# A change to a kernel

A Trainium2 kernel in Tile. Each change is traced through the code before it is run; then its result is given, and at the end why.

## The inputs

From the reference program:

~~~python
D_MODEL = 1024
BATCH = 1
SEQ = 2048
DEPTH = 1
PLE_DIM = 256
EXPAND = 2
D_MIX = EXPAND * D_MODEL
GLA_WIDTH = D_MIX // 2
GLA_HEADS = 4
GLA_KEY_WIDTH = GLA_WIDTH // 2
GLA_HEAD_K = GLA_KEY_WIDTH // GLA_HEADS
GLA_HEAD_V = GLA_WIDTH // GLA_HEADS
GLA_GATE_RANK = 16
GLA_GATE_NORMALIZER = 16.0
GLA_CHUNK = 64
SSD_WIDTH = D_MIX - GLA_WIDTH
SSD_HEAD_DIM = 64
SSD_HEADS = SSD_WIDTH // SSD_HEAD_DIM
SSD_GROUPS = 2
SSD_HEADS_PER_GROUP = SSD_HEADS // SSD_GROUPS
SSD_STATE = 128
SSD_CONV = 4
SSD_CHUNK = 64
SSD_CONV_DIM = SSD_WIDTH + 2 * SSD_GROUPS * SSD_STATE
EPS = 1e-6
SPLIT_SIZES = (GLA_KEY_WIDTH, GLA_KEY_WIDTH, GLA_WIDTH, GLA_WIDTH, GLA_GATE_RANK, SSD_WIDTH, SSD_CONV_DIM, SSD_HEADS)
D_IN_PROJ = sum(SPLIT_SIZES)
kernel_name = 'hymba_gla_ssd_hybrid_block'
_first_inputs = setup_inputs
_narrow_inputs = setup_inputs
~~~

The reference program's inputs, by name, type and shape:

~~~text
x: float32 [1, 2048, 1024]
p: float32 [1, 1, 2048, 256]
norm_w: float32 [1, 1024]
w_in: float32 [1, 1024, 5664]
gla_gate_up: float32 [1, 16, 512]
gla_gate_b: float32 [1, 512]
gla_norm_w: float32 [1, 256]
conv_w: float32 [1, 4, 1536]
conv_b: float32 [1, 1536]
dt_bias: float32 [1, 16]
a_log: float32 [1, 16]
d_skip: float32 [1, 16]
ssd_norm_w: float32 [1, 1024]
w_out: float32 [1, 2048, 1024]
w_pe: float32 [1, 256, 1024]
w_pe_gate: float32 [1, 1024, 1024]
pe_norm_w: float32 [1, 1024]
final_norm_w: float32 [1024]
~~~

## The kernel

This version passes the check below.

~~~python
from contextlib import ExitStack
import concourse.bass as bass
from concourse import mybir
from concourse._compat import with_exitstack
F32 = mybir.dt.float32
F32R = mybir.dt.float32r
BF16 = mybir.dt.bfloat16
I32 = mybir.dt.int32
AF = mybir.ActivationFunctionType
ALU = mybir.AluOpType
PSUM = bass.MemoryType.PSUM
DRAM = bass.MemoryType.DRAM
P = 128
D = 1024
KT = D // P
TB = 512
NT = TB // P
EPS = 1e-6
GH = 4
SCALE_K = P ** -0.5
C_NW, C_PW, C_FW, C_SW, C_GW, C_D, C_CW, C_CB, C_DTB, C_AL = 0, 8, 16, 24, 32, 34, 42, 90, 102, 118
C_N = 134
M_ID, M_TRI, M_ONE, M_N = 0, 128, 256, 384
SB = {"tmp": 4, "wraw": 2, "whi": 4, "wlo": 4, "rb": 1, "urb": 1, "v": 1, "amh": 1, "bc": 2, "sg": 1, "qm": 2, "km": 2, "kn": 1, "st": 2,
      "bt": 1, "ctl": 1, "xs": 1, "cb": 1, "bn": 1, "xd": 2, "xh": 1, "ec": 1, "em": 3, "sq": 1, "lrT": 1}
T_B, T_C, T_XS, T_Z, T_Q, T_K = 0, 2, 4, 12, 20, 24
@with_exitstack
def hybrid_kernel(ctx, tc, x_nat, x_t, p_t, w_t, w_n0, w_n, w_o, w_g, w_p, prm, gup, cst, out):
    nc = tc.nc
    mm = nc.tensor.matmul
    act = nc.scalar.activation
    tt = nc.vector.tensor_tensor
    stt = nc.vector.scalar_tensor_tensor
    NB = x_t.shape[0]
    const = ctx.enter_context(tc.tile_pool(name="const", bufs=1))
    state = ctx.enter_context(tc.tile_pool(name="state", bufs=1))
    big = ctx.enter_context(tc.tile_pool(name="big", bufs=1))
    wp = ctx.enter_context(tc.tile_pool(name="wp", bufs=2))
    sb = ctx.enter_context(tc.tile_pool(name="sb", bufs=2))
    sm = ctx.enter_context(tc.tile_pool(name="sm", bufs=2))
    psd = ctx.enter_context(tc.tile_pool(name="psd", bufs=4, space=PSUM))
    pss = ctx.enter_context(tc.tile_pool(name="pss", bufs=4, space=PSUM))
    dr = ctx.enter_context(tc.tile_pool(name="dr", bufs=2, space=DRAM))
    cf = const.tile([P, M_N], F32, name="cf")
    pr = const.tile([P, C_N], F32, name="pr")
    nc.sync.dma_start(out=pr, in_=prm)
    ht0 = big.tile([P, KT, TB], F32, name="ht", tag="ht")
    raw0 = wp.tile([P, 1152], F32, name="wraw", tag="wraw", bufs=SB["wraw"])
    nc.sync.dma_start(out=ht0[:, 0, :], in_=x_t[0, :, 0, :])
    nc.sync.dma_start(out=raw0[:, 0:576], in_=w_n0[0, :, 0:576])
    nc.sync.dma_start(out=ht0[:, 1, :], in_=x_t[0, :, 1, :])
    nc.sync.dma_start(out=ht0[:, 2, :], in_=x_t[0, :, 2, :])
    nc.sync.dma_start(out=raw0[:, 576:1152], in_=w_n0[0, :, 576:1152])
    nc.sync.dma_start(out=ht0[:, 3, :], in_=x_t[0, :, 3, :])
    ident = cf[:, M_ID:M_ID + P]
    tri = cf[:, M_TRI:M_TRI + P]
    ones = cf[:, M_ONE:M_ONE + P]
    rst = const.tile([P, TB], BF16, name="rst")
    maski = const.tile([P, P], I32, name="maski")
    eps1 = const.tile([P, 1], F32, name="eps1")
    nc.vector.memset(eps1, EPS)
    eps4 = const.tile([P, 1], F32, name="eps4")
    nc.vector.memset(eps4, 4.0 * EPS)
    aneg = const.tile([P, 16], F32, name="aneg")
    act(out=aneg[:, 0:1], in_=eps1, func=AF.Exp)
    hcw = const.tile([P, 60], F32, name="hcw")
    hgw = const.tile([P, 2], F32, name="hgw")
    gst = const.tile([P, 512], F32R, name="gst")
    def late_consts():
        nc.gpsimd.memset(rst, 1.0)
        nc.gpsimd.memset(rst.rearrange("p (a b) -> p a b", b=P)[:, :, 0:1], 0.0)
        nc.vector.tensor_copy(out=maski, in_=tri)
        nc.vector.tensor_scalar_mul(out=hcw, in0=pr[:, C_CW:C_CW + 60], scalar1=0.5)
        nc.vector.tensor_scalar_mul(out=hgw, in0=pr[:, C_GW:C_GW + 2], scalar1=0.5)
        graw = sb.tile([P, 512], F32, name="graw", tag="tmp", bufs=SB["tmp"])
        nc.sync.dma_start(out=graw, in_=gup)
        nc.scalar.copy(out=gst, in_=graw)
        for r in (32, 96):
            tt(out=gst[r:r + 32], in0=graw[r:r + 32], in1=gst[r:r + 32].bitcast(F32), op=ALU.subtract)
    def first_loads():
        for k in range(4, KT):
            nc.sync.dma_start(out=ht0[:, k, :], in_=x_t[0, :, k, :])
    halo = state.tile([P, 12, 3], F32, name="halo")
    gT = []
    for h in range(GH):
        t = state.tile([P, 256], F32, name=f"gT{h}")
        nc.gpsimd.memset(t, 0.0)
        gT.append(t)
    sS = []
    for g in range(2):
        t = state.tile([P, 512], F32, name=f"sS{g}")
        nc.gpsimd.memset(t, 0.0)
        sS.append(t)
    gD = []
    for h in range(GH):
        t = sm.tile([P, NT + 1], F32, name="gD", tag=f"gD{h}", bufs=2)
        nc.gpsimd.memset(t, 0.0)
        gD.append(t)
    LAST_TAGS = {KT - 4: ("qm", "km", "qm", "km"), KT - 3: ("em", "em", "em", "amh")}
    plan = []
    for b in range(NB):
        def natural(src):
            plan.extend((src[i], 1152 if src is w_n0 else 1024, None) for i in range(2))
        def tseq(lst, tags=None):
            plan.extend((s, 1024, tags) for s in lst)
        def oseq(q):
            plan.extend((w_o[q, i], 1024, None) for i in range(4))
        natural(w_n0)
        if b == 0:
            natural(w_n[0])
        tseq([w_t[T_B], w_t[T_C]] + [w_t[T_XS + i] for i in range(2)])
        if b:
            natural(w_n[0])
        tseq([w_t[T_XS + i] for i in range(2, 4)])
        tseq([w_t[T_Q], w_t[T_K], w_t[T_Q + 1], w_t[T_K + 1]])
        tseq([w_t[T_Z + i] for i in range(4)])
        natural(w_n[1])
        natural(w_n[2])
        tseq([w_t[T_B + 1], w_t[T_C + 1]])
        oseq(2)
        tseq([w_t[T_XS + 4 + i] for i in range(2)])
        natural(w_n[3])
        tseq([w_t[T_XS + 4 + i] for i in range(2, 4)])
        natural(w_n[4])
        tseq([w_t[T_Q + 2], w_t[T_K + 2]])
        oseq(0)
        natural(w_n[5])
        natural(w_n[6])
        tseq([w_t[T_Q + 3], w_t[T_K + 3]])
        tseq([w_t[T_Z + 4 + i] for i in range(4)])
        oseq(1)
        oseq(3)
        for i in range(8):
            if i % 4 == 0:
                tseq([w_p[i // 4]])
            tseq([w_g[i]], LAST_TAGS.get(i) if b == NB - 1 else None)
    ready = []
    cursor = [0]
    def prep_w(raw=None):
        if cursor[0] == len(plan):
            return
        src, n, tags = plan[cursor[0]]
        cursor[0] += 1
        if raw is None:
            raw = wp.tile([P, n], F32, name="wraw", tag="wraw", bufs=SB["wraw"])
            nc.sync.dma_start(out=raw, in_=src)
        res = []
        hn = n // 2
        for i in range(2):
            pool, th, tl = (sb, tags[2 * i], tags[2 * i + 1]) if tags else (wp, "whi", "wlo")
            hi = pool.tile([P, hn], F32R, name="whi", tag=th, bufs=SB[th])
            lo = pool.tile([P, hn], F32R, name="wlo", tag=tl, bufs=SB[tl])
            s = raw[:, i * hn:(i + 1) * hn]
            nc.scalar.copy(out=hi, in_=s)
            tt(out=lo, in0=s, in1=hi.bitcast(F32), op=ALU.subtract)
            res.append((hi, lo))
        ready.append(res)
    def take_w():
        while len(ready) < 2 and cursor[0] < len(plan):
            prep_w()
        return ready.pop(0)
    side = []
    def step():
        for g in list(side):
            try:
                next(g)
            except StopIteration:
                side.remove(g)
    def drain(g):
        while g in side:
            step()
    def dense_t(rhi, rlo, n=TB, wt=None):
        ps = psd.tile([P, TB], F32, name="psd")[:, 0:n]
        wt = wt or take_w()
        for i in range(2):
            hi, lo = wt[i]
            for kk in range(4):
                k = 4 * i + kk
                sl = slice(kk * P, (kk + 1) * P)
                mm(out=ps, lhsT=hi[:, sl], rhs=rhi(k), start=(k == 0), stop=False)
                mm(out=ps, lhsT=hi[:, sl], rhs=rlo(k), start=False, stop=False)
                mm(out=ps, lhsT=lo[:, sl], rhs=rhi(k), start=False, stop=(k == KT - 1))
        return ps
    def dense_n(n, ug):
        per = 2 if n == 256 else 1
        banks = [psd.tile([P, TB], F32, name="psd") for _ in range(NT // per)]
        outs = [banks[t // per][:, (t % per) * n:(t % per + 1) * n] for t in range(NT)]
        for i in range(2):
            wt = take_w()
            for t in range(NT):
                for kk in range(4):
                    k = 4 * i + kk
                    hi, lo = wt[kk // 2]
                    sl = slice((kk % 2) * n, (kk % 2 + 1) * n)
                    ts = slice(t * P, (t + 1) * P)
                    first = k == 0 and t % per == 0
                    last = k == KT - 1
                    mm(out=outs[t], lhsT=ug(0, k)[:, ts], rhs=hi[:, sl], start=first, stop=False,
                       skip_group_check=True)
                    mm(out=outs[t], lhsT=ug(0, k)[:, ts], rhs=lo[:, sl], start=False, stop=False,
                       skip_group_check=True)
                    mm(out=outs[t], lhsT=ug(1, k)[:, ts], rhs=hi[:, sl], start=False, stop=last,
                       skip_group_check=True)
            if i == 0:
                step()
        return banks, outs
    def rsqrt_tiny(s, n, scale, eps):
        ms = sm.tile([P, n], F32, name="ms", tag="ms")
        nc.vector.tensor_scalar(out=ms, in0=s, scalar1=scale, scalar2=eps, op0=ALU.mult, op1=ALU.add)
        y = sm.tile([P, n], F32, name="yy", tag="yy")
        sh = sm.tile([P, n], I32, name="sh", tag="sh")
        nc.vector.tensor_scalar(out=sh, in0=ms.bitcast(I32), scalar1=1, scalar2=None,
                                op0=ALU.logical_shift_right)
        nc.vector.tensor_scalar(out=y.bitcast(I32), in0=sh, scalar1=-1, scalar2=0x5F3759DF,
                                op0=ALU.mult, op1=ALU.add)
        q = sm.tile([P, n], F32, name="qq", tag="qq")
        c = 0.375 ** 0.5
        tt(out=q, in0=y, in1=y, op=ALU.mult)
        stt(out=q, in0=q, scalar=c, in1=ms, op0=ALU.mult, op1=ALU.mult)
        stt(out=q, in0=q, scalar=-1.25 / c, in1=q, op0=ALU.add, op1=ALU.mult)
        stt(out=y, in0=q, scalar=1.875, in1=y, op0=ALU.add, op1=ALU.mult)
        tt(out=q, in0=y, in1=y, op=ALU.mult)
        stt(out=q, in0=q, scalar=-0.5, in1=ms, op0=ALU.mult, op1=ALU.mult)
        stt(out=y, in0=q, scalar=1.5, in1=y, op0=ALU.add, op1=ALU.mult)
        return y
    def rstd_ln(ps, scale, eps_ap, n=TB, tag="rb"):
        ms = sb.tile([P, n], F32, name="rms", tag="tmp", bufs=SB["tmp"])
        act(out=ms, in_=ps, func=AF.Identity, scale=scale, bias=eps_ap)
        y = sb.tile([P, n], F32, name="rbc", tag=tag, bufs=SB[tag])
        act(out=y, in_=ms, func=AF.Ln)
        act(out=y, in_=y, func=AF.Exp, scale=-0.5)
        q = sb.tile([P, n], F32, name="rq", tag="tmp", bufs=SB["tmp"])
        act(out=q, in_=y, func=AF.Square)
        stt(out=q, in0=q, scalar=-0.5, in1=ms, op0=ALU.mult, op1=ALU.mult)
        stt(out=y, in0=q, scalar=1.5, in1=y, op0=ALU.add, op1=ALU.mult)
        return y
    def sum_bc(*parts, n=TB):
        ps = pss.tile([P, TB], F32, name="pss")[:, 0:n]
        for i, a in enumerate(parts):
            mm(out=ps, lhsT=ones, rhs=a, start=(i == 0), stop=(i == len(parts) - 1))
        return ps
    def rstd_tok(parts, scale, eps, n=TB):
        nt = n // P
        ps = pss.tile([P, TB], F32, name="pss")
        for i, a in enumerate(parts):
            for t in range(nt):
                mm(out=ps[:, t:t + 1], lhsT=a[:, t * P:(t + 1) * P], rhs=ones[:, 0:1],
                   start=(i == 0 and t == 0), stop=(i == len(parts) - 1), skip_group_check=True)
        return rsqrt_tiny(ps[:, 0:nt], nt, scale, eps)
    def bcast_tok(rs, nt=NT):
        dg = sb.tile([P, nt, P], F32, name="dg", tag="tmp", bufs=SB["tmp"])
        for t in range(nt):
            nc.vector.tensor_scalar_mul(out=dg[:, t, :], in0=ident, scalar1=rs[:, t:t + 1])
        return sum_bc(dg.rearrange("p a b -> p (a b)"), n=nt * P)
    class SumSq:
        def __init__(self, eng=None, tag="sq"):
            self.acc = None
            self.tag = tag
            self.eng = eng or nc.gpsimd
        def add(self, src, cs=slice(0, TB), last=False):
            if self.acc is None:
                self.acc = sb.tile([P, TB], F32, name="sq0", tag=self.tag, bufs=SB[self.tag])
                act(out=self.acc, in_=src, func=AF.Square)
                return
            sq = sb.tile([P, cs.stop - cs.start], F32, name="sqt", tag="tmp", bufs=SB["tmp"])
            act(out=sq, in_=src, func=AF.Square)
            if last:
                return (self.acc[:, cs], sq)
            self.eng.tensor_tensor(out=self.acc[:, cs], in0=self.acc[:, cs], in1=sq, op=ALU.add)
    def u_scale_steps(b, res):
        hs = sm.tile([P, 2, NT], F32, name="uss", tag="uss")
        for t in range(NT):
            r = slice(b * TB + t * P, b * TB + (t + 1) * P)
            xn = [sb.tile([P, D // 2], F32, name="xn", tag="bc", bufs=SB["bc"]) for _ in range(2)]
            for i in range(2):
                nc.sync.dma_start(out=xn[i], in_=x_nat[r, i * (D // 2):(i + 1) * (D // 2)])
            yield
            for i in range(2):
                act(out=xn[i], in_=xn[i], func=AF.Square, accum_out=hs[:, i, t:t + 1])
        ss = sm.tile([P, NT], F32, name="us", tag="us")
        tt(out=ss, in0=hs[:, 0], in1=hs[:, 1], op=ALU.add)
        rs = rsqrt_tiny(ss, NT, 1.0 / D, EPS)
        yield
        ps = bcast_tok(rs)
        rb = sb.tile([P, TB], F32, name="urb", tag="urb", bufs=SB["urb"])
        nc.scalar.copy(out=rb, in_=ps)
        res.append(rb)
    def u_steps(b, rb, res, src=None):
        u = big.tile([P, 2, KT, TB], F32R, name="u", tag="u")
        res.append(u)
        for k in range(KT):
            xp = sb.tile([P, TB], F32, name="xp", tag="tmp", bufs=SB["tmp"])
            if src is None:
                nc.sync.dma_start(out=xp, in_=x_t[b, :, k, :])
            stt(out=xp, in0=xp if src is None else src[:, k, :], scalar=pr[:, C_NW + k:C_NW + k + 1], in1=rb, op0=ALU.mult, op1=ALU.mult)
            nc.scalar.copy(out=u[:, 0, k, :], in_=xp)
            eng = nc.gpsimd if src is None or k % 2 else nc.vector
            eng.tensor_tensor(out=u[:, 1, k, :], in0=xp, in1=u[:, 0, k, :].bitcast(F32), op=ALU.subtract)
            yield
    corr = []
    def halo_corr():
        w = hcw[:, 0:48].rearrange("p (c j) -> p c j", j=4)
        c = sm.tile([P, 12, 3], F32, name="corr", tag="corr", bufs=1)
        q = sm.tile([P, 12, 2], F32, name="corq", tag="corq", bufs=1)
        mul = nc.gpsimd.tensor_tensor
        mul(out=c, in0=halo, in1=w[:, :, 0:1].broadcast_to([P, 12, 3]), op=ALU.mult)
        for j in (1, 2):
            n = 3 - j
            mul(out=q[:, :, 0:n], in0=halo[:, :, j:3], in1=w[:, :, j:j + 1].broadcast_to([P, 12, n]), op=ALU.mult)
            mul(out=c[:, :, 0:n], in0=c[:, :, 0:n], in1=q[:, :, 0:n], op=ALU.add)
        corr[:] = [c]
    def conv_silu(ps, cc, dst):
        acc = sb.tile([P, TB], F32, name="acc", tag="tmp", bufs=SB["tmp"])
        w = lambda j: hcw[:, cc * 4 + j:cc * 4 + j + 1]
        act(out=acc, in_=ps, func=AF.Identity, scale=w(3), bias=hcw[:, 48 + cc:49 + cc])
        for j in (2, 1, 0):
            s = 3 - j
            stt(out=acc[:, s:TB], in0=ps[:, 0:TB - s], scalar=w(j), in1=acc[:, s:TB],
                op0=ALU.mult, op1=ALU.add)
        if corr:
            tt(out=acc[:, 0:3], in0=acc[:, 0:3], in1=corr[0][:, cc, :], op=ALU.add)
        nc.vector.tensor_copy(out=halo[:, cc, :], in_=ps[:, TB - 3:TB])
        th = sb.tile([P, TB], F32, name="th", tag="tmp", bufs=SB["tmp"])
        act(out=th, in_=acc, func=AF.Tanh)
        stt(out=dst, in0=th, scalar=1.0, in1=acc, op0=ALU.add, op1=ALU.mult)
    def lr_steps(lrn, lrT, dtr, cx):
        lps = pss.tile([P, TB], F32, name="pss")
        for t in range(NT):
            nc.tensor.transpose(out=lps[:, t * P:(t + 1) * P], in_=lrn[:, t].rearrange("p a b -> p (a b)"),
                                identity=ident)
        nc.scalar.copy(out=lrT, in_=lps)
        tt(out=lrT[64:128], in0=lps[64:128], in1=lrT[64:128].bitcast(F32), op=ALU.subtract)
        NS = NT * 16
        flat = lambda a: a.rearrange("p a b -> p (a b)")
        dtf = flat(dtr)
        wk = sb.tile([P, 5, NS], F32, name="wk", tag="tmp", bufs=SB["tmp"])
        e, r, s1, s2, po = (wk[:, i, :] for i in range(5))
        act(out=e, in_=dtf, func=AF.Abs)
        act(out=e, in_=e, func=AF.Exp, scale=-1.0)
        nc.vector.tensor_scalar_add(out=r, in0=e, scalar1=2.0)
        nc.vector.reciprocal(out=r, in_=r)
        tt(out=s1, in0=e, in1=r, op=ALU.mult)
        tt(out=s2, in0=s1, in1=s1, op=ALU.mult)
        nc.vector.tensor_scalar_mul(out=po, in0=s2, scalar1=2.0 / 17)
        for c in (15, 13, 11, 9, 7, 5, 3):
            stt(out=po, in0=po, scalar=2.0 / c, in1=s2, op0=ALU.add, op1=ALU.mult)
        stt(out=po, in0=po, scalar=2.0, in1=s1, op0=ALU.add, op1=ALU.mult)
        dt = sm.tile([P, NT, 16], F32, name="dt", tag="dt", bufs=1)
        stt(out=flat(dt), in0=dtf, scalar=0.0, in1=po, op0=ALU.max, op1=ALU.add)
        dta = sm.tile([P, NT, 16], F32, name="dta", tag="dta", bufs=1)
        tt(out=dta, in0=dt, in1=aneg.unsqueeze(1).broadcast_to([P, NT, 16]), op=ALU.mult)
        yield
        yield
        yield
        yield
        yield
        cps = pss.tile([P, TB], F32, name="pss")
        mm(out=cps[:, 0:NS], lhsT=tri, rhs=flat(dta), start=True, stop=True)
        mm(out=cps[:, NS:2 * NS], lhsT=ones, rhs=flat(dta), start=True, stop=True)
        tps = pss.tile([P, TB], F32, name="pss")
        for t in range(NT):
            mm(out=tps[0:16, t * P:(t + 1) * P], lhsT=dta[:, t, :], rhs=tri, start=True, stop=True)
        ct = sb.tile([P, TB], F32, name="ct", tag="tmp", bufs=SB["tmp"])
        nc.vector.tensor_copy(out=ct[0:16], in_=tps[0:16])
        ect = sb.tile([P, TB], F32, name="ect", tag="tmp", bufs=SB["tmp"])
        act(out=ect[0:16], in_=tps[0:16], func=AF.Exp)
        cd = dr.tile([NT, 16, P], F32, name="cd")
        nc.gpsimd.dma_start(out=cd.rearrange("t h i -> h t i"), in_=ct[0:16].rearrange("h (t i) -> h t i", i=P))
        ecd = dr.tile([NT, 16, P], F32, name="ecd")
        nc.gpsimd.dma_start(out=ecd.rearrange("t h i -> h t i"), in_=ect[0:16].rearrange("h (t i) -> h t i", i=P))
        cum = sm.tile([P, NT, 16], F32, name="cum", tag="cum", bufs=1)
        nc.vector.tensor_copy(out=flat(cum), in_=cps[:, 0:NS])
        elast = sm.tile([P, NT, 16], F32, name="elast", tag="elast", bufs=1)
        act(out=flat(elast), in_=cps[:, NS:2 * NS], func=AF.Exp)
        dte = sm.tile([P, NT, 16], F32, name="dte", tag="dte", bufs=1)
        tt(out=flat(dte), in0=cps[:, NS:2 * NS], in1=flat(cum), op=ALU.subtract)
        act(out=flat(dte), in_=flat(dte), func=AF.Exp)
        cx.update(dt=dt, cum=cum, elast=elast, dte=dte, cd=cd, ecd=ecd)
    def loga_steps(lrT, heads, bcs):
        for h in heads:
            gps = pss.tile([P, TB], F32, name="pss")
            mm(out=gps, lhsT=gst[:, h * P:(h + 1) * P], rhs=lrT, start=True, stop=True)
            e = sb.tile([P, TB], F32, name="ge", tag="tmp", bufs=SB["tmp"])
            act(out=e, in_=gps, func=AF.Abs)
            act(out=e, in_=e, func=AF.Exp, scale=-1.0)
            act(out=e, in_=e, func=AF.Ln, bias=1.0)
            stt(out=e, in0=gps, scalar=0.0, in1=e, op0=ALU.min, op1=ALU.subtract)
            bc = sb.tile([P, NT, P], F32, name="bc", tag="bc", bufs=SB["bc"])
            nc.vector.tensor_tensor_scan(out=bc.rearrange("p a b -> p (a b)"), data0=rst, data1=e,
                                         initial=0.0, op0=ALU.mult, op1=ALU.add)
            bcs[h] = bc
        yield
    def gla_decay(h, bc):
        b63 = sm.tile([P, NT], F32, name="b63", tag="b63")
        nc.vector.tensor_copy(out=b63, in_=bc[:, :, 63])
        gd = sm.tile([P, NT + 1], F32, name="gD", tag=f"gD{h}", bufs=2)
        nc.vector.tensor_copy(out=gd[:, 0:1], in_=gD[h][:, NT:NT + 1])
        tt(out=gd[:, 1:NT + 1], in0=bc[:, :, P - 1], in1=b63, op=ALU.subtract)
        gD[h] = gd
        fs = sm.tile([P, NT], F32, name="fs", tag="fs")
        tt(out=fs, in0=gd[:, 0:NT], in1=b63, op=ALU.add)
        act(out=fs, in_=fs, func=AF.Exp, scale=1.0 / 16)
        tt(out=bc, in0=bc, in1=b63.unsqueeze(2).broadcast_to([P, NT, P]), op=ALU.subtract)
        qm = sb.tile([P, NT, P], F32, name="qm", tag="qm", bufs=SB["qm"])
        km = sb.tile([P, NT, P], F32, name="km", tag="km", bufs=SB["km"])
        act(out=qm, in_=bc, func=AF.Exp, scale=1.0 / 16)
        act(out=km, in_=bc, func=AF.Exp, scale=-1.0 / 16)
        return fs, qm, km
    def split3(ps, a, v, t, stop):
        mm(out=ps, lhsT=a[:, 0, t, :], rhs=v[:, 0, t, :], start=True, stop=False)
        mm(out=ps, lhsT=a[:, 0, t, :], rhs=v[:, 1, t, :], start=False, stop=False)
        mm(out=ps, lhsT=a[:, 1, t, :], rhs=v[:, 0, t, :], start=False, stop=stop)
    def gla_steps(h, v, sg, fs, qm, km, mq):
        sps = pss.tile([P, TB], F32, name="pss")
        tps = pss.tile([P, TB], F32, name="pss")
        for t in range(NT):
            mm(out=sps[:, t * P:(t + 1) * P], lhsT=km[:, t, :], rhs=qm[:, t, :], start=True, stop=True)
        am = sb.tile([P, NT, P], F32, name="am", tag="tmp", bufs=SB["tmp"])
        nc.gpsimd.memset(am, 0.0)
        nc.vector.copy_predicated(out=am, mask=maski.unsqueeze(1).broadcast_to([P, NT, P]),
                                  data=sps.rearrange("p (a b) -> p a b", b=P))
        amh = sb.tile([P, 2, NT, P], F32R, name="amh", tag="amh", bufs=SB["amh"])
        nc.scalar.copy(out=amh[:, 0], in_=am)
        tt(out=amh[:, 1], in0=am, in1=amh[:, 0].bitcast(F32), op=ALU.subtract)
        for t in range(NT):
            nc.tensor.transpose(out=tps[:, t * P:(t + 1) * P], in_=km[:, t, :], identity=ident)
        kn = sb.tile([P, 2, NT, P], F32R, name="kn", tag="kn", bufs=SB["kn"])
        tp3 = tps.rearrange("p (a b) -> p a b", b=P)
        nc.scalar.copy(out=kn[:, 0], in_=tp3)
        tt(out=kn[:, 1], in0=tp3, in1=kn[:, 0].bitcast(F32), op=ALU.subtract)
        yield
        ss = sm.tile([P, NT], F32, name="gss", tag="gss")
        rs_in = []
        for i in range(2):
            ops = pss.tile([P, TB], F32, name="pss")
            ups = pss.tile([P, TB], F32, name="pss")
            rs_in.append(ops)
            for j in range(2):
                t = 2 * i + j
                cs = slice(j * 256, (j + 1) * 256)
                split3(ups[:, cs], kn, v, t, True)
                st = sb.tile([P, 256], F32, name="st", tag="st", bufs=SB["st"])
                act(out=st, in_=gT[h], func=AF.Copy, scale=fs[:, t:t + 1])
                tt(out=gT[h], in0=st, in1=ups[:, cs], op=ALU.add)
                split3(ops[:, cs], amh, v, t, False)
                mm(out=ops[:, cs], lhsT=qm[:, t, :], rhs=st, start=False, stop=True)
                act(out=st, in_=ops[:, cs], func=AF.Square, accum_out=ss[:, t:t + 1])
            if i == 0:
                yield
        rs = rsqrt_tiny(ss, NT, 1.0 / 256, EPS)
        for t in range(NT):
            stt(out=sg[:, t, :], in0=rs_in[t // 2][:, (t % 2) * 256:(t % 2 + 1) * 256],
                scalar=rs[:, t:t + 1], in1=sg[:, t, :], op0=ALU.mult, op1=ALU.mult)
        yield
        for e2 in range(2):
            ps = pss.tile([P, TB], F32, name="pss")
            for t in range(NT):
                nc.tensor.transpose(out=ps[:, t * P:(t + 1) * P], in_=sg[:, t, e2 * P:(e2 + 1) * P],
                                    identity=ident)
            kt = 2 * (h % 2) + e2
            w = hgw[:, e2:e2 + 1]
            act(out=mq[:, 0, kt, :], in_=ps, func=AF.Copy, scale=w)
            stt(out=mq[:, 1, kt, :], in0=ps, scalar=w, in1=mq[:, 0, kt, :].bitcast(F32),
                op0=ALU.mult, op1=ALU.subtract)
            if e2 == 0:
                yield
    def ssd_steps(g, bt, ctl, xs, cx):
        h8 = slice(8 * g, 8 * g + 8)
        S = sS[g]
        S3 = S.rearrange("p (h c) -> p h c", c=64)
        dt, cum, elast, dte, cd, ecd = (cx[n] for n in ("dt", "cum", "elast", "dte", "cd", "ecd"))
        bps = pss.tile([P, TB], F32, name="pss")
        for t in range(NT):
            nc.tensor.transpose(out=bps[:, t * P:(t + 1) * P], in_=bt[:, t, :], identity=ident)
        bn = sb.tile([P, 2, NT, P], F32R, name="bn", tag="bn", bufs=SB["bn"])
        bp3 = bps.rearrange("p (a b) -> p a b", b=P)
        nc.scalar.copy(out=bn[:, 0], in_=bp3)
        tt(out=bn[:, 1], in0=bp3, in1=bn[:, 0].bitcast(F32), op=ALU.subtract)
        cps = pss.tile([P, TB], F32, name="pss")
        for t in range(NT):
            mm(out=cps[:, t * P:(t + 1) * P], lhsT=bt[:, t, :], rhs=ctl[:, t, :], start=True, stop=True)
        cb = sb.tile([P, NT, P], F32, name="cb", tag="cb", bufs=SB["cb"])
        tt(out=cb, in0=cps.rearrange("p (a b) -> p a b", b=P),
           in1=tri.unsqueeze(1).broadcast_to([P, NT, P]), op=ALU.mult)
        def make_x(t):
            xps = pss.tile([P, TB], F32, name="pss")
            for m in range(4):
                nc.tensor.transpose(out=xps[:, m * P:(m + 1) * P], in_=xs[:, m, t * P:(t + 1) * P], identity=ident)
            xd = sb.tile([P, 8, 64], F32, name="xd", tag="xd", bufs=SB["xd"])
            tt(out=xd, in0=xps.rearrange("p (h c) -> p h c", c=64),
               in1=dt[:, t, h8].unsqueeze(2).broadcast_to([P, 8, 64]), op=ALU.mult)
            xe = sb.tile([P, 8, 64], F32, name="xe", tag="tmp", bufs=SB["tmp"])
            nc.gpsimd.tensor_tensor(out=xe, in0=xd, in1=dte[:, t, h8].unsqueeze(2).broadcast_to([P, 8, 64]),
                                    op=ALU.mult)
            xh = sb.tile([P, 2, 512], F32R, name="xh", tag="xh", bufs=SB["xh"])
            xef = xe.rearrange("p h c -> p (h c)")
            nc.scalar.copy(out=xh[:, 0, :], in_=xef)
            nc.gpsimd.tensor_tensor(out=xh[:, 1, :], in0=xef, in1=xh[:, 0, :].bitcast(F32), op=ALU.subtract)
            return xd, xh
        def make_m(t):
            ems = []
            for q in range(2):
                em = sb.tile([P, 4, P], F32, name="em", tag="em", bufs=SB["em"])
                h4 = 8 * g + 4 * q
                nc.sync.dma_start(out=em, in_=cd[t, h4:h4 + 4, :].partition_broadcast(P))
                for hh in range(4):
                    nc.vector.tensor_scalar(out=em[:, hh, :], in0=em[:, hh, :],
                                            scalar1=cum[:, t, h4 + hh:h4 + hh + 1], scalar2=0.0,
                                            op0=ALU.subtract, op1=ALU.min)
                act(out=em, in_=em, func=AF.Exp)
                tt(out=em, in0=em, in1=cb[:, t, :].unsqueeze(1).broadcast_to([P, 4, P]), op=ALU.mult)
                ems.append(em)
            ec = sb.tile([P, 4, P], F32, name="ec", tag="ec", bufs=SB["ec"])
            for hf in range(2):
                src = ecd[t].rearrange("(m two) i -> two m i", two=2)[hf, 4 * g:4 * g + 4, :]
                nc.sync.dma_start(out=ec[64 * hf:64 * hf + 64], in_=src.partition_broadcast(64))
            return ems, ec
        yield
        nx = make_x(0)
        nm = make_m(0)
        yield
        for t in range(NT):
            ts = slice(t * P, (t + 1) * P)
            xd, xh = nx
            ems, ec = nm
            ips = pss.tile([P, TB], F32, name="pss")
            for m in range(4):
                mm(out=ips[:, m * P:(m + 1) * P], lhsT=S[:, m * P:(m + 1) * P], rhs=ctl[:, t, :],
                   start=True, stop=True)
            yps = pss.tile([P, TB], F32, name="pss")
            for m in range(4):
                for z in range(2):
                    mm(out=yps[64 * z:64 * z + 64, m * P:(m + 1) * P], lhsT=xd[:, 2 * m + z, :],
                       rhs=ems[m // 2][:, 2 * (m % 2) + z, :], start=True, stop=True)
            nps = pss.tile([P, TB], F32, name="pss")
            mm(out=nps, lhsT=bn[:, 0, t, :], rhs=xh[:, 0, :], start=True, stop=False)
            mm(out=nps, lhsT=bn[:, 0, t, :], rhs=xh[:, 1, :], start=False, stop=False)
            mm(out=nps, lhsT=bn[:, 1, t, :], rhs=xh[:, 0, :], start=False, stop=True)
            nc.gpsimd.tensor_tensor(out=S3, in0=S3, in1=elast[:, t, h8].unsqueeze(2).broadcast_to([P, 8, 64]),
                                    op=ALU.mult)
            tt(out=S, in0=S, in1=nps, op=ALU.add)
            tt(out=ec, in0=ec, in1=ips.rearrange("p (m i) -> p m i", i=P), op=ALU.mult)
            for m in range(4):
                stt(out=xs[:, m, ts], in0=xs[:, m, ts], scalar=pr[:, C_D + 4 * g + m:C_D + 4 * g + m + 1],
                    in1=yps[:, m * P:(m + 1) * P], op0=ALU.mult, op1=ALU.add)
            tt(out=xs[:, :, ts], in0=xs[:, :, ts], in1=ec, op=ALU.add)
            if t + 1 < NT:
                nx = make_x(t + 1)
                nm = make_m(t + 1)
                yield
    def ssd_norm_steps(g, xs, sqs, mq):
        yield
        ps = sum_bc(sqs.acc)
        y = rstd_ln(ps, 1.0 / 512, eps4)
        for m in range(4):
            stt(out=xs[:, m, :], in0=xs[:, m, :], scalar=pr[:, C_SW + 4 * g + m:C_SW + 4 * g + m + 1],
                in1=y, op0=ALU.mult, op1=ALU.mult)
            nc.scalar.copy(out=mq[:, 0, m, :], in_=xs[:, m, :])
            nc.gpsimd.tensor_tensor(out=mq[:, 1, m, :], in0=xs[:, m, :], in1=mq[:, 0, m, :].bitcast(F32), op=ALU.subtract)
    def final_steps(b, ht, parts, cs, deng, pool=()):
        n = cs.stop - cs.start
        if b == NB - 1:
            rs = rstd_tok(parts, 1.0 / D, EPS, n)
            yield
            yp = bcast_tok(rs, n // P)
            if pool:
                yf = sb.tile([P, n], F32, name="yf", tag="urb", bufs=SB["urb"])
                nc.scalar.copy(out=yf, in_=yp)
        else:
            yf, yp = rstd_ln(sum_bc(*parts, n=n), 1.0 / D, eps1, n), None
            yield
        for d in range(KT):
            w = pr[:, C_FW + d:C_FW + d + 1]
            hd = ht[:, d, cs]
            if d in pool:
                nc.gpsimd.tensor_tensor(out=hd, in0=hd, in1=w.broadcast_to([P, n]), op=ALU.mult)
                nc.gpsimd.tensor_tensor(out=hd, in0=hd, in1=yf, op=ALU.mult)
            else:
                stt(out=hd, in0=hd, scalar=w, in1=yf if yp is None else yp, op0=ALU.mult, op1=ALU.mult)
            if d % 2:
                deng.dma_start(out=out[b, :, d - 1:d + 1, cs], in_=ht[:, d - 1:d + 1, cs])
                yield
    def new_mq():
        return big.tile([P, 2, 4, TB], F32R, name="mq", tag="mq", bufs=2)
    ures = []
    rbs = []
    first_loads()
    um = [new_mq(), new_mq()]
    usq = [SumSq(), SumSq(nc.vector, "urb")]
    def first_split(k):
        w = pr[:, C_NW + k:C_NW + k + 1]
        hi, lo = um[k // 4][:, 0, k % 4, :], um[k // 4][:, 1, k % 4, :]
        act(out=hi, in_=ht0[:, k, :], func=AF.Copy, scale=w)
        stt(out=lo, in0=ht0[:, k, :], scalar=w, in1=hi.bitcast(F32), op0=ALU.mult, op1=ALU.subtract)
    first_split(0)
    prep_w(raw0)
    for k in range(1, 4):
        first_split(k)
    for k in range(4):
        usq[k % 2].add(ht0[:, k, :])
    for k in range(4, KT):
        first_split(k)
        usq[k % 2].add(ht0[:, k, :])
        if k == 5:
            prep_w()
            nc.sync.dma_start(out=cf, in_=cst)
    tt(out=usq[0].acc, in0=usq[0].acc, in1=usq[1].acc, op=ALU.add)
    with tc.high_priority():
        rn = rstd_tok((usq[0].acc,), 1.0 / D, EPS)
    def first_u_steps():
        with tc.high_priority():
            rb = bcast_tok(rn)
        act(out=aneg, in_=pr[:, C_AL:C_AL + 16], func=AF.Exp)
        nc.vector.tensor_scalar_mul(out=aneg, in0=aneg, scalar1=-1.0)
        yield from u_steps(0, rb, ures, ht0)
    pending_final = None
    for b in range(NB):
        if b:
            u = ures.pop(0)
        else:
            gu = first_u_steps()
            side.append(gu)
            step()
        ug = lambda s, k: u[:, s, k, :]
        urhi = lambda k: u[:, 0, k, :]
        urlo = lambda k: u[:, 1, k, :]
        if pending_final is not None:
            side.append(pending_final)
        cx = {}
        bcs = {}
        umg = lambda s, k: um[k // 4][:, s, k % 4, :]
        vx = []
        def dense_v(h):
            n = 256 if h else 288
            if b == 0 and h == 0:
                banks, outs = dense_n(n, umg)
            else:
                banks, outs = dense_n(n, ug)
            v = sb.tile([P, 2, NT, 256], F32R, name="v", tag="v", bufs=SB["v"])
            if h == 0:
                for t in range(NT):
                    if b:
                        nc.scalar.copy(out=v[:, 0, t, :], in_=outs[t][:, 0:256])
                    else:
                        if t % 2 == 0:
                            vx.append(sb.tile([P, 2, 256], F32, name="vx", tag="em", bufs=SB["em"]))
                        act(out=vx[-1][:, t % 2, :], in_=outs[t][:, 0:256], func=AF.Copy, scale=rn[:, t:t + 1])
            else:
                for i in range(2):
                    ps = banks[i].rearrange("p (a b) -> p a b", b=256)
                    hi = v[:, 0, 2 * i:2 * i + 2, :]
                    nc.scalar.copy(out=hi, in_=ps)
                    tt(out=v[:, 1, 2 * i:2 * i + 2, :], in0=ps, in1=hi.bitcast(F32), op=ALU.subtract)
            return v, outs
        def g_unit(un=None, after=None):
            banks, outs = dense_n(256, un or ug)
            if after is not None:
                after()
            sg = sb.tile([P, NT, 256], F32, name="sg", tag="sg", bufs=SB["sg"])
            for i in range(2):
                sl = sg[:, 2 * i:2 * i + 2, :].rearrange("p a b -> p (a b)")
                src = banks[i]
                if un is not None:
                    src = sb.tile([P, TB], F32, name="gx", tag="tmp", bufs=SB["tmp"])
                    for j in range(2):
                        act(out=src[:, j * 256:(j + 1) * 256], in_=outs[2 * i + j], func=AF.Copy,
                            scale=rn[:, 2 * i + j:2 * i + j + 1])
                act(out=sl, in_=src, func=AF.Tanh, scale=0.5)
                stt(out=sl, in0=sl, scalar=1.0, in1=src, op0=ALU.add, op1=ALU.mult)
            return sg
        def qk_units(h):
            fs, qm, km = gla_decay(h, bcs[h])
            qf = qm.rearrange("p a b -> p (a b)")
            kf = km.rearrange("p a b -> p (a b)")
            ps = dense_t(urhi, urlo)
            stt(out=qf, in0=ps, scalar=SCALE_K, in1=qf, op0=ALU.mult, op1=ALU.mult)
            step()
            ps = dense_t(urhi, urlo)
            tt(out=kf, in0=ps, in1=kf, op=ALU.mult)
            step()
            return fs, qm, km
        def gla_units(h, v, mq, sg=None, fqk=None):
            if sg is None:
                sg = g_unit()
                step()
            gen = gla_steps(h, v, sg, *(fqk or qk_units(h)), mq)
            side.append(gen)
            return gen
        def ssd_units(g, before, between):
            ps = dense_t(urhi, urlo)
            bt = sb.tile([P, NT, P], F32, name="bt", tag="bt", bufs=SB["bt"])
            conv_silu(ps, 8 + g, bt.rearrange("p a b -> p (a b)"))
            step()
            ps = dense_t(urhi, urlo)
            ctl = sb.tile([P, NT, P], F32, name="ctl", tag="ctl", bufs=SB["ctl"])
            conv_silu(ps, 10 + g, ctl.rearrange("p a b -> p (a b)"))
            step()
            before()
            xs = sb.tile([P, 4, TB], F32, name="xs", tag="xs", bufs=SB["xs"])
            for m in range(4):
                ps = dense_t(urhi, urlo)
                conv_silu(ps, 4 * g + m, xs[:, m, :])
                step()
                if m == 1:
                    mid = between()
            gen = ssd_steps(g, bt, ctl, xs, cx)
            side.append(gen)
            return xs, gen, mid
        def z_units(g, xs, mq):
            sqs = SumSq()
            for m in range(4):
                ps = dense_t(urhi, urlo)
                th = sb.tile([P, TB], F32, name="zth", tag="tmp", bufs=SB["tmp"])
                act(out=th, in_=ps, func=AF.Tanh, scale=0.5)
                stt(out=th, in0=th, scalar=1.0, in1=ps, op0=ALU.add, op1=ALU.mult)
                tt(out=xs[:, m, :], in0=xs[:, m, :], in1=th, op=ALU.mult)
                sqs.add(xs[:, m, :])
                step()
            gen = ssd_norm_steps(g, xs, sqs, mq)
            side.append(gen)
            return gen
        def out_proj(ht, mq, done=None):
            for d2 in range(4):
                wt = take_w()
                for i in range(2):
                    d = 2 * d2 + i
                    ps = psd.tile([P, TB], F32, name="psd")
                    hi, lo = wt[i]
                    for k in range(4):
                        sl = slice(k * P, (k + 1) * P)
                        mm(out=ps, lhsT=hi[:, sl], rhs=mq[:, 0, k, :], start=(k == 0), stop=False)
                        mm(out=ps, lhsT=hi[:, sl], rhs=mq[:, 1, k, :], start=False, stop=False)
                        mm(out=ps, lhsT=lo[:, sl], rhs=mq[:, 0, k, :], start=False, stop=(k == 3))
                    tt(out=ht[:, d, :], in0=ht[:, d, :], in1=ps, op=ALU.add)
                    if done is not None:
                        done(d)
                step()
        lrn = sb.tile([P, NT, 4, 32], F32, name="lrn", tag="xd", bufs=SB["xd"])
        nc.gpsimd.memset(lrn, 0.0)
        nc.gpsimd.memset(lrn[:, :, 0:2, 16:17], 1.0)
        v0, outs = dense_v(0)
        dtr = sm.tile([P, NT, 16], F32, name="dtr", tag="dtr", bufs=1)
        for t in range(NT):
            r = 1.0 if b else rn[:, t:t + 1]
            nc.vector.tensor_scalar_mul(out=lrn[:, t, :, 0:16],
                                        in0=outs[t][:, 256:272].unsqueeze(1).broadcast_to([P, 4, 16]), scalar1=r)
            stt(out=dtr[:, t, :], in0=outs[t][:, 272:288], scalar=r, in1=pr[:, C_DTB:C_DTB + 16],
                op0=ALU.mult, op1=ALU.add)
            if b:
                tt(out=v0[:, 1, t, :], in0=outs[t][:, 0:256], in1=v0[:, 0, t, :].bitcast(F32), op=ALU.subtract)
        step()
        if b == 0:
            late_consts()
            def first_evac():
                drain(gu)
                for i in range(2):
                    vs = v0[:, :, 2 * i:2 * i + 2, :]
                    nc.scalar.copy(out=vs[:, 0], in_=vx[i])
                    nc.gpsimd.tensor_tensor(out=vs[:, 1], in0=vx[i], in1=vs[:, 0].bitcast(F32), op=ALU.subtract)
            sg0 = g_unit(umg, first_evac)
            u = ures.pop(0)
        lrT = sb.tile([P, TB], F32R, name="lrT", tag="lrT", bufs=SB["lrT"])
        ps = dense_t(urhi, urlo)
        bt0 = sb.tile([P, NT, P], F32, name="bt", tag="bt", bufs=SB["bt"])
        conv_silu(ps, 8, bt0.rearrange("p a b -> p (a b)"))
        side.append(lr_steps(lrn, lrT, dtr, cx))
        step()
        ps = dense_t(urhi, urlo)
        ctl0 = sb.tile([P, NT, P], F32, name="ctl", tag="ctl", bufs=SB["ctl"])
        conv_silu(ps, 10, ctl0.rearrange("p a b -> p (a b)"))
        step()
        xs = sb.tile([P, 4, TB], F32, name="xs", tag="xs", bufs=SB["xs"])
        for m in range(4):
            ps = dense_t(urhi, urlo)
            conv_silu(ps, m, xs[:, m, :])
            if m == 1:
                side.append(loga_steps(lrT, (0, 1), bcs))
            step()
            if m == 1 and b:
                sg0 = g_unit()
                step()
        gs = ssd_steps(0, bt0, ctl0, xs, cx)
        side.append(gs)
        if b:
            ht = big.tile([P, KT, TB], F32, name="ht", tag="ht")
            nc.sync.dma_start(out=ht, in_=x_t[b])
        else:
            ht = ht0
        mqa = new_mq()
        g0 = gla_units(0, v0, mqa, sg0)
        fqk = qk_units(1)
        drain(gs)
        mqc = new_mq()
        gn = z_units(0, xs, mqc)
        v1, _ = dense_v(1)
        step()
        g1 = gla_units(1, v1, mqa, None, fqk)
        def mid_v2():
            drain(g1)
            r = dense_v(2)[0]
            step()
            return r
        def mid_c():
            drain(gn)
            out_proj(ht, mqc)
            side.append(loga_steps(lrT, (2, 3), bcs))
        xs, gs, v2 = ssd_units(1, mid_c, mid_v2)
        mqb = new_mq()
        halo_corr()
        g2 = gla_units(2, v2, mqb)
        out_proj(ht, mqa)
        v3, _ = dense_v(3)
        step()
        g3 = gla_units(3, v3, mqb)
        drain(gs)
        if b + 1 < NB:
            gr = u_scale_steps(b + 1, rbs)
            side.append(gr)
        mqd = new_mq()
        gn = z_units(1, xs, mqd)
        drain(g3)
        if b + 1 < NB:
            drain(gr)
        out_proj(ht, mqb)
        drain(gn)
        if b + 1 < NB:
            gu = u_steps(b + 1, rbs.pop(), ures)
            side.append(gu)
        hw = [None, None]
        hsq = SumSq()
        def h_done(d):
            if d % 4 == 0:
                hw[d // 4] = new_mq()
            hd = ht[:, d, :]
            w = pr[:, C_PW + d:C_PW + d + 1]
            hq = hw[d // 4]
            act(out=hq[:, 0, d % 4, :], in_=hd, func=AF.Copy, scale=w)
            stt(out=hq[:, 1, d % 4, :], in0=hd, scalar=w, in1=hq[:, 0, d % 4, :].bitcast(F32),
                op0=ALU.mult, op1=ALU.subtract)
            hsq.add(hd)
        out_proj(ht, mqd, h_done)
        praw = wp.tile([P, 2 * TB], F32, name="praw", tag="wraw", bufs=SB["wraw"])
        nc.sync.dma_start(out=praw, in_=p_t[b])
        pbl = sb.tile([P, 2, 2 * TB], F32R, name="pbl", tag="v", bufs=SB["v"])
        pb, pl = pbl[:, 0], pbl[:, 1]
        nc.scalar.copy(out=pb, in_=praw)
        tt(out=pl, in0=praw, in1=pb.bitcast(F32), op=ALU.subtract)
        yh = None
        last = b == NB - 1
        full, h0, h1 = slice(0, TB), slice(0, TB // 2), slice(TB // 2, TB)
        if last:
            jobs = [(d, full) for d in range(KT - 4)] + [(d, hf) for hf in (h0, h1) for d in range(KT - 4, KT)]
        else:
            jobs = [(d, full) for d in range(KT)]
        fsq = SumSq()
        gw = {}
        tails = []
        for d, cs in jobs:
            n = cs.stop - cs.start
            if d % 4 == 0 and cs.start == 0:
                wpe = take_w()
                pp = sb.tile([P, 4, TB], F32, name="pp", tag="xs", bufs=SB["xs"])
                for j in range(4):
                    pps = psd.tile([P, TB], F32, name="psd")
                    for k in range(2):
                        sl = slice(j * P, (j + 1) * P)
                        hi, lo = wpe[k]
                        ks = slice(k * TB, (k + 1) * TB)
                        mm(out=pps, lhsT=hi[:, sl], rhs=pb[:, ks], start=(k == 0), stop=False)
                        mm(out=pps, lhsT=hi[:, sl], rhs=pl[:, ks], start=False, stop=False)
                        mm(out=pps, lhsT=lo[:, sl], rhs=pb[:, ks], start=False, stop=(k == 1))
                    nc.scalar.copy(out=pp[:, j, :], in_=pps)
                if yh is None:
                    yh = rstd_ln(sum_bc(hsq.acc), 1.0 / D, eps1)
                step()
            if d not in gw:
                gw[d] = take_w()
            gps = dense_t(lambda k: hw[k // 4][:, 0, k % 4, cs], lambda k: hw[k // 4][:, 1, k % 4, cs], n, gw[d])
            th = sb.tile([P, n], F32, name="gth", tag="tmp", bufs=SB["tmp"])
            tt(out=th, in0=yh[:, cs], in1=gps, op=ALU.mult)
            act(out=th, in_=th, func=AF.Tanh, scale=0.5)
            stt(out=th, in0=th, scalar=1.0, in1=pp[:, d % 4, cs], op0=ALU.add, op1=ALU.mult)
            stt(out=ht[:, d, cs], in0=th, scalar=0.5, in1=ht[:, d, cs], op0=ALU.mult, op1=ALU.add)
            parts = fsq.add(ht[:, d, cs], cs, last=(d == KT - 1 and last))
            step()
            if d == KT - 1:
                fin = final_steps(b, ht, parts or (fsq.acc,), cs, nc.sync if last else nc.gpsimd,
                                  (() if not last else range(4, 8) if cs.start == 0 else ()))
                if last:
                    tails.append(fin)
            if last and (d, cs) in jobs[-4:-1]:
                next(tails[0])
        while side:
            step()
        for f in tails:
            for _ in f:
                pass
        pending_final = fin
def pack(x, p, norm_w, w_in, gla_gate_up, gla_gate_b, gla_norm_w, conv_w, conv_b, dt_bias, a_log, d_skip,
         ssd_norm_w, w_out, w_pe, w_pe_gate, pe_norm_w, final_norm_w):
    import numpy as np
    c = np.ascontiguousarray
    x = np.asarray(x)[0]
    p = np.asarray(p)[0, 0]
    w = np.asarray(w_in)[0]
    T = x.shape[0]
    nb = T // TB
    f = np.float32
    def tchunk(m):
        r, n = m.shape
        return m.reshape(r // P, P, n // P, P).transpose(2, 1, 0, 3)
    def nchunk(m):
        n = m.shape[1]
        return m.reshape(2, 4, P, n).transpose(0, 2, 1, 3).reshape(2, P, 4 * n)
    o = {}
    q0, k0, v0, g0, l0, z0, x0, b0, c0, d0 = 0, 512, 1024, 2048, 3072, 3088, 4112, 5136, 5392, 5648
    tcols = [(b0, 256), (c0, 256), (x0, 1024), (z0, 1024), (q0, 512), (k0, 512)]
    o["x_nat"] = c(x)
    o["x_t"] = c(x.T.reshape(KT, P, nb, TB).transpose(2, 1, 0, 3))
    o["p_t"] = c(p.T.reshape(2, P, nb, TB).transpose(2, 1, 0, 3).reshape(nb, P, 2 * TB))
    o["w_t"] = c(np.concatenate([tchunk(w[:, a:a + n]) for a, n in tcols], 0).reshape(28, P, KT * P))
    o["w_n0"] = c(nchunk(np.concatenate([w[:, v0:v0 + 256], w[:, l0:l0 + 16], w[:, d0:d0 + 16]], 1)))
    nat = []
    for h in range(GH):
        if h:
            nat.append(nchunk(w[:, v0 + 256 * h:v0 + 256 * h + 256]))
        nat.append(nchunk(w[:, g0 + 256 * h:g0 + 256 * h + 256]))
    o["w_n"] = c(np.stack(nat))
    wo = np.asarray(w_out)[0].reshape(4, 4, P, 4, 2, P)
    o["w_o"] = c(wo.transpose(0, 3, 2, 4, 1, 5).reshape(4, 4, P, 1024))
    o["w_g"] = c(tchunk(np.asarray(w_pe_gate)[0]).reshape(8, P, KT * P))
    o["w_p"] = c(np.asarray(w_pe)[0].reshape(2, P, 2, 512).transpose(2, 1, 0, 3).reshape(2, P, 1024))
    def cols(a, n):
        return np.asarray(a).reshape(n, P).T
    rows = lambda a: np.broadcast_to(np.asarray(a).reshape(1, 16), (P, 16))
    cw = np.asarray(conv_w)[0].reshape(4, 12, P).transpose(2, 1, 0).reshape(P, 48)
    dsk = np.repeat(np.asarray(d_skip)[0], 64)
    o["prm"] = c(np.concatenate([
        cols(norm_w, 8), cols(pe_norm_w, 8), cols(final_norm_w, 8), cols(ssd_norm_w, 8), cols(gla_norm_w, 2),
        cols(dsk, 8), cw, cols(conv_b, 12), rows(dt_bias), rows(a_log)], 1))
    gs = np.zeros((P, 512), f)
    for r in range(4):
        gs[32 * r:32 * r + 16] = np.asarray(gla_gate_up)[0]
    for r in range(2):
        gs[32 * r + 16] = np.asarray(gla_gate_b)[0]
    o["gup"] = gs
    o["cst"] = c(np.concatenate([np.eye(P, dtype=f), np.triu(np.ones((P, P), f)), np.ones((P, P), f)], 1))
    return o
_ORDER = ["x_nat", "x_t", "p_t", "w_t", "w_n0", "w_n", "w_o", "w_g", "w_p", "prm", "gup", "cst"]
def kernel(**inputs):
    import numpy as np
    import concourse.bacc as bacc
    import concourse.tile as tile
    from concourse.bass_utils import run_bass_kernel_spmd
    packed = pack(**inputs)
    nc = bacc.Bacc("TRN2", target_bir_lowering=False, num_devices=1)
    arrays, args = {}, []
    for name in _ORDER:
        a = packed[name]
        arrays[name] = a
        args.append(nc.dram_tensor(name, a.shape, mybir.dt.from_np(a.dtype), kind="ExternalInput").ap())
    nb = packed["x_t"].shape[0]
    args.append(nc.dram_tensor("out_t", (nb, P, KT, TB), F32, kind="ExternalOutput").ap())
    with tile.TileContext(nc) as tc:
        hybrid_kernel(tc, *args)
    r = run_bass_kernel_spmd(nc, [arrays], core_ids=[0])
    y = np.asarray(r.results[0]["out_t"])
    return np.ascontiguousarray(y.transpose(0, 3, 2, 1).reshape(1, nb * TB, D))
~~~

## The check

Each version is built for the chip and then run in the instruction-level simulator with its race detector on. The run must end, and the outputs must be finite and agree with the reference within bounds. A version can fail by a data race, a semaphore race, a deadlock, NaN or inf, wrong values, a read of memory that it has not written, or a refusal by the build. The simulator fills memory that was never written with NaN and refuses most reads of bytes that still belong to an earlier tile. Tile gives a tile its slot at its first write; tiles of one tag take their slots in the order in which the code first writes them, while other ready work may be reordered; a deadlock over slots is found when the kernel is built.

## Change 1, to the kernel above

~~~diff
--- before.py
+++ after.py
@@ -368,14 +368,14 @@
         nc.gpsimd.dma_start(out=cd.rearrange("t h i -> h t i"), in_=ct[0:16].rearrange("h (t i) -> h t i", i=P))
         ecd = dr.tile([NT, 16, P], F32, name="ecd")
         nc.gpsimd.dma_start(out=ecd.rearrange("t h i -> h t i"), in_=ect[0:16].rearrange("h (t i) -> h t i", i=P))
-        cum = sm.tile([P, NT, 16], F32, name="cum", tag="cum", bufs=1)
-        nc.vector.tensor_copy(out=flat(cum), in_=cps[:, 0:NS])
+        ncum = sm.tile([P, NT, 16], F32, name="ncum", tag="ncum", bufs=1)
+        nc.vector.tensor_scalar_mul(out=flat(ncum), in0=cps[:, 0:NS], scalar1=-1.0)
         elast = sm.tile([P, NT, 16], F32, name="elast", tag="elast", bufs=1)
         act(out=flat(elast), in_=cps[:, NS:2 * NS], func=AF.Exp)
         dte = sm.tile([P, NT, 16], F32, name="dte", tag="dte", bufs=1)
-        tt(out=flat(dte), in0=cps[:, NS:2 * NS], in1=flat(cum), op=ALU.subtract)
+        tt(out=flat(dte), in0=cps[:, NS:2 * NS], in1=flat(ncum), op=ALU.add)
         act(out=flat(dte), in_=flat(dte), func=AF.Exp)
-        cx.update(dt=dt, cum=cum, elast=elast, dte=dte, cd=cd, ecd=ecd)
+        cx.update(dt=dt, ncum=ncum, elast=elast, dte=dte, cd=cd, ecd=ecd)
     def loga_steps(lrT, heads, bcs):
         for h in heads:
             gps = pss.tile([P, TB], F32, name="pss")
@@ -468,7 +468,7 @@
         h8 = slice(8 * g, 8 * g + 8)
         S = sS[g]
         S3 = S.rearrange("p (h c) -> p h c", c=64)
-        dt, cum, elast, dte, cd, ecd = (cx[n] for n in ("dt", "cum", "elast", "dte", "cd", "ecd"))
+        dt, ncum, elast, dte, cd, ecd = (cx[n] for n in ("dt", "ncum", "elast", "dte", "cd", "ecd"))
         bps = pss.tile([P, TB], F32, name="pss")
         for t in range(NT):
             nc.tensor.transpose(out=bps[:, t * P:(t + 1) * P], in_=bt[:, t, :], identity=ident)
@@ -504,11 +504,9 @@
                 h4 = 8 * g + 4 * q
                 nc.sync.dma_start(out=em, in_=cd[t, h4:h4 + 4, :].partition_broadcast(P))
                 for hh in range(4):
-                    nc.vector.tensor_scalar(out=em[:, hh, :], in0=em[:, hh, :],
-                                            scalar1=cum[:, t, h4 + hh:h4 + hh + 1], scalar2=0.0,
-                                            op0=ALU.subtract, op1=ALU.min)
-                act(out=em, in_=em, func=AF.Exp)
-                tt(out=em, in0=em, in1=cb[:, t, :].unsqueeze(1).broadcast_to([P, 4, P]), op=ALU.mult)
+                    act(out=em[:, hh, :], in_=em[:, hh, :], func=AF.Exp, bias=ncum[:, t, h4 + hh:h4 + hh + 1])
+                stt(out=em, in0=em, scalar=1.0, in1=cb[:, t, :].unsqueeze(1).broadcast_to([P, 4, P]),
+                    op0=ALU.min, op1=ALU.mult)
                 ems.append(em)
             ec = sb.tile([P, 4, P], F32, name="ec", tag="ec", bufs=SB["ec"])
             for hf in range(2):
~~~

### Trace

1. Hunks in order.
   - `lr_steps`: tile `cum` (pool `sm`, tag "cum", bufs=1, [128,4,16] fp32) becomes `ncum` under tag "ncum". A `tensor_scalar_mul` by -1.0 from PSUM `cps[:, 0:NS]` replaces the copy. `dte` becomes `cps[:, NS:2*NS] + ncum`. The dict key is renamed.
   - `ssd_steps` head: unpacks `ncum` in place of `cum`.
   - `make_m`: four VectorE subtract-and-min ops and one wide Exp become four ScalarE Exps with a [128,1] bias. A `scalar_tensor_tensor` (min 1.0, then multiply by `cb`) replaces the `tt`. It touches `em` (tag "em", bufs 3), `cb` and `ncum`. No PSUM bank or hand-written semaphore changes.

2. Names first. Does any reader still use `cum`? The old readers were the `dte` line, `cx.update`, the unpacking in `ssd_steps` and the `scalar1=` operand in `make_m`. All four are in the diff. The unpacking reads `cx[n]` for `("dt", "ncum", "elast", "dte", "cd", "ecd")`, and `cx.update(dt=dt, ncum=ncum, ...)` supplies each of those keys. No KeyError.

3. Is `ncum` written before it is read?
   - `lr_steps` writes all 64 columns through `flat(ncum)` from `cps[:, 0:NS]`, which the `tri` matmul fills with NS = 64 columns.
   - `lr_steps` joins `side` after the first `conv_silu` and yields five times. The step beside `bt0` reaches its first yield, `ctl0` the second, and xs m=0,1,2 the third to fifth. The step at m=3 runs the tail, including `cx.update`.
   - `gs = ssd_steps(0, ...)` is appended only after that loop, and its body reads `cx` at its first `next`, later still. For b>0 one extra step comes earlier.
   - Every write of `ncum` is therefore traced before its first read, and Tile derives the dependency from that order.

4. Slots. Tag "ncum" takes one slot of 4·16·4 = 256 bytes per partition, exactly what "cum" took, and "cum" is gone, so space is unchanged. With bufs=1, block b+1 needs the slot while block b's `ssd_steps(1)` reads it. `drain(gs)` in block b issues those reads before block b+1 begins, so the release does not depend on a later write. No cycle arises.

5. The `dte` arithmetic: `cps_last + (-cum)` equals `cps_last - cum` exactly in fp32, because negation is exact. The `tt` takes one PSUM input (`cps`) and one SBUF input (`ncum`), within the one-PSUM-tensor limit. The value is the decay from token j to the end of the tile, at most about zero, so its Exp stays at or below about 1.

6. Are the new ScalarE operands legal? `bias=ncum[:, t, h4+hh:h4+hh+1]` is [128,1] fp32 in SBUF, a form the kernel already uses in `bias=hcw[:, 48 + cc:49 + cc]`. Indices: t=0, g=0, q=0 gives columns 0..3; g=0, q=1 gives 4..7; t=3, g=1, q=1 gives 12..15. All lie inside 16. The Trainium skill's ScalarE page defines the instruction as `func(scale*in + bias)`, applied as one rounded fma, so with scale 1 the argument is `c_i - c_j`, the same number the removed subtract made.

7. The new `stt`: `em` is [128,4,128] fp32 in SBUF, and `cb` is broadcast over the head axis with step 0. Both start at partition 0 with fp32 data, so the quadrant hazard for two SBUF inputs does not arise. Its output overwrites `em` at the same positions it reads. The operation is `min(em, 1.0) * cb`, in the order op0 then op1.

8. Hazards around `em`. The DMA writes the whole tile, four Exps each rewrite their own 128-column slice in place, the `stt` covers the tile, and the matmuls in the t loop read it. Tile orders each pair through the tile's access history. The removed VectorE ops carried no explicit waits. The three "em" slots keep the same first writer, the DMA. Neither a race nor a slot cycle appears.

9. Now the range of the Exp argument. Which elements are positive? `em[j, h, i]` holds `cum_i - cum_j`. `dta = dt * aneg` with `aneg = -exp(a_log)`, so `cum` decreases along the 128 tokens. Where i >= j the difference is at most about 0. Where i < j it is positive: for j=127, i=0 it is the sum of 127 values of `dt*exp(a_log)`. In the old code `scalar2=0.0, op1=ALU.min` capped it at 0 before Exp. That cap is now gone from ahead of the Exp, and the bound is applied afterwards to its result.

10. Do the masked elements spoil the output? `cb` is multiplied by `tri` (upper triangular, zero where i < j). If Exp gives a finite large value, min makes it 1 and 1·0 = 0. If Exp gives +inf, min(inf, 1.0) is still 1 and the product 0. On paper the product is finite, and for i >= j the min also trims rounding above 1. The matmul operand therefore matches the old one.

11. Can the Exp overflow inside the kernel? fp32 exp exceeds its range above about 88.7. Over 127 steps that needs an average `dt*exp(a_log)` near 0.70.
    - The values of `a_log` and `dt_bias` sit in `setup_inputs`, which is left out.
    - `dt` is a softplus of a projection plus bias. With exp(a_log) of several units, as decay rates spread over sixteen heads usually have, a `dt` of 0.1 suffices. With exp(a_log) = 1, a `dt` near softplus(0) = 0.69 is already on the line.
    - One head out of 16, in one of the tiles of 2048 tokens, is enough. The first candidate is t=0, g=0, row 127, column 0.

12. Step 10 cleans the value only in the next instruction. The act itself writes +inf into `em`, an SBUF tile, and the `stt` then reads it as an operand. The listed failures include NaN and inf as such, and the simulator uses NaN as its marker for bad data. Whether it tests every intermediate result for finiteness or only outputs is not printed. The Trainium skill does not say. This question stays open in the code.

13. Weighing. Names, slots, indices, operand legality, ordering and the final arithmetic all close. One exposure remains: the unclamped `act(... func=AF.Exp, bias=ncum[...])` on the masked half, which probably overflows for the faster-decaying heads of a 128-token tile, at the first `make_m`. If intermediate values are checked, the run would stop there with an inf. If only the outputs are checked, `op0=ALU.min` would close it. The forecast leans to an inf on the way, with a pass as the close alternative.

Verdict before the run: it produces NaN or inf (chance of passing: 42 in 100).

### Result

The version produced NaN or inf.

~~~text
NonfiniteError: dt.float32@em_970_set:[[512, 128], [1, 128]]_acted has 222 nonfinite elements, 1.35498046875%
~~~

## Trying a fix

Steps 11 and 12 found it: the 222 nonfinite values are 1.35498046875% of one 128 by 128 head slice of `em`, just written by the unclamped Exp, before `op0=ALU.min` can act. A repair has to bound the argument ahead of Exp, keeping `bias=ncum`.

~~~diff
--- before.py
+++ after.py
@@ -504,6 +504,9 @@
                 h4 = 8 * g + 4 * q
                 nc.sync.dma_start(out=em, in_=cd[t, h4:h4 + 4, :].partition_broadcast(P))
+                stt(out=em, in0=em, scalar=-1.0, in1=ncum[:, t, h4:h4 + 4].unsqueeze(2).broadcast_to([P, 4, P]),
+                    op0=ALU.mult, op1=ALU.max)
                 for hh in range(4):
-                    act(out=em[:, hh, :], in_=em[:, hh, :], func=AF.Exp, bias=ncum[:, t, h4 + hh:h4 + hh + 1])
+                    act(out=em[:, hh, :], in_=em[:, hh, :], func=AF.Exp, scale=-1.0,
+                        bias=ncum[:, t, h4 + hh:h4 + hh + 1])
                 stt(out=em, in0=em, scalar=1.0, in1=cb[:, t, :].unsqueeze(1).broadcast_to([P, 4, P]),
                     op0=ALU.min, op1=ALU.mult)
~~~

The new `stt` leaves `max(-c_i, -c_j)`, so Exp with `scale=-1.0` and `bias=ncum` sees `min(c_i, c_j) - c_j`, never above zero. Masked elements give about 1 and `cb` zeroes them; the others keep their old argument. No tile is added. The in-place `stt` matches position for position, and its broadcast operand has the shape class already used for `cb`. The remaining risk is a refusal of a form or a second fault hidden behind the first. Chance of passing: 92 in 100.

The patched version passed the check.

The pass confirms that bounding the argument ahead of Exp cures the fault for the check; nothing was run on a chip. The four biased ScalarE Exps stay. Given up is the saving in VectorE elements: the added `stt` covers as many as the four removed operations did. The VectorE instructions per `em` tile are still two where the first kernel had five, and `op0=ALU.min` is now redundant. The forecast's "shape class already used for `cb`" holds only for the shape `[P, 4, P]`: `cb` repeats over heads, `ncum` along tokens, as `dt` does over columns in `make_x`.

## Why change 1 failed

The rule that decides is the simulator's: an activation result has to be finite where it is written, even if a later instruction would bound it. Before the change, `op0=ALU.subtract, op1=ALU.min` with `scalar2=0.0` held the argument at or below zero ahead of Exp. A chip likely gives right values: by ordinary arithmetic min(inf, 1) is 1, and `cb` is 0 there.

On a chip. Only the checker objects to this; by the code and the pages no harm to the result on a chip follows (not run).

The trace in hindsight. The forecast was right. Steps 9 and 11 decided it: the cap left the front of Exp, and 127 steps averaging about 0.70 pass 88.7 (88.7/127 = 0.698).

Step 3 is false in "For b>0 one extra step comes earlier". There are two: `g_unit()` runs `dense_n`, which calls `step()` at `i == 0`, and another `step()` follows. That second one runs the tail, still before `gs` is appended, so the conclusion holds.

Step 8's "The three "em" slots keep the same first writer, the DMA" is too wide: it holds for the tiles of `make_m`, but `vx` and, through `LAST_TAGS`, three weight tiles take that tag too, and compute engines write those first. The change leaves them as they were, so the conclusion holds.

Step 11 rested on the unprinted `setup_inputs` and guessed the decay rates; the message settles that overflow occurs, but not at which head and tile. Step 12's open doubt is settled too: the simulator tests the activation's result, not outputs alone. The patched version showed no second fault.

To carry over. When a clamp is moved from before an Exp to after it, work out the exponent's range on the masked positions as well, because this simulator checks each activation result before a later min or mask can clean it.
